# A change to a kernel

A Trainium2 kernel in Tile for eight cores. Each change is traced through the code before it is run; then its result is given, and at the end why.

## The inputs

From the reference program:

~~~python
D_MODEL = 2048
BATCH = 1
SEQ = 256
DEPTH = 1
N_MEM = 256
MLSTM_WIDTH = D_MODEL // 2
MLSTM_HEADS = 4
MLSTM_HEAD_DIM = MLSTM_WIDTH // MLSTM_HEADS
MLSTM_CHUNK = 64
CONV_WIDTH = 4
ATTN_WIDTH = D_MODEL - MLSTM_WIDTH
ATTN_HEAD_DIM = 128
ATTN_HEADS = ATTN_WIDTH // ATTN_HEAD_DIM
DILATED_PATTERNS = ((128, 1), (512, 4), (2048, 16))
ATTN_BLOCK = 128
REL_BUCKETS = 32
REL_MAX_DISTANCE = 2048
XATTN_HEADS = 4
XATTN_HEAD_DIM = D_MODEL // XATTN_HEADS
FFN_HIDDEN = -(-8 * D_MODEL // (3 * 256)) * 256
DEEPNORM_ALPHA = (2 * DEPTH) ** 0.25
DEEPNORM_BETA = (8 * DEPTH) ** -0.25
LN_EPS = 1e-5
IN_SPLITS = (MLSTM_WIDTH, MLSTM_WIDTH, MLSTM_WIDTH, MLSTM_WIDTH, MLSTM_HEADS, MLSTM_HEADS,
             ATTN_WIDTH, ATTN_WIDTH, ATTN_WIDTH)
IN_WIDTH = sum(IN_SPLITS)
kernel_name = "hymba_mlstm_dilated_attn_deepnorm"
_drawn_inputs = setup_float32
def setup_float32(seed: int = 0) -> dict:
    key = jax.random.key(0)
    ks = jax.random.split(key, 24)
    nrm = lambda k, shape, scale: jax.random.normal(k, shape, jnp.float32) * scale
    beta = DEEPNORM_BETA
    col_scales = (1.0, 1.0, beta, 1.0, 1.0, 1.0, 1.0, 1.0, beta)
    col_scale = jnp.concatenate([jnp.full((n,), s, jnp.float32) for n, s in zip(IN_SPLITS, col_scales)])
    x = nrm(ks[0], (BATCH, SEQ, D_MODEL), 1.0)
    mem = nrm(ks[1], (BATCH, N_MEM, D_MODEL), 1.0)
    w_in = nrm(ks[2], (DEPTH, D_MODEL, IN_WIDTH), D_MODEL ** -0.5) * col_scale
    forget_init = jnp.tile(jnp.linspace(3.0, 6.0, MLSTM_HEADS, dtype=jnp.float32)[None], (DEPTH, 1))
    gate_b = jnp.concatenate([nrm(ks[3], (DEPTH, MLSTM_HEADS), 0.1),
                              forget_init + nrm(ks[4], (DEPTH, MLSTM_HEADS), 0.1)], axis=-1)
    conv_w = nrm(ks[5], (DEPTH, CONV_WIDTH, 2 * MLSTM_WIDTH), CONV_WIDTH ** -0.5)
    conv_b = nrm(ks[6], (DEPTH, 2 * MLSTM_WIDTH), 0.02)
    mh_g = 1.0 + nrm(ks[7], (DEPTH, MLSTM_WIDTH), 0.02)
    rel_bias = nrm(ks[8], (REL_BUCKETS, ATTN_HEADS), 0.5)
    w_out = nrm(ks[9], (DEPTH, D_MODEL, D_MODEL), D_MODEL ** -0.5) * beta
    xq = nrm(ks[10], (DEPTH, D_MODEL, D_MODEL), D_MODEL ** -0.5)
    xk = nrm(ks[11], (DEPTH, D_MODEL, D_MODEL), D_MODEL ** -0.5)
    xv = nrm(ks[12], (DEPTH, D_MODEL, D_MODEL), D_MODEL ** -0.5) * beta
    xo = nrm(ks[13], (DEPTH, D_MODEL, D_MODEL), D_MODEL ** -0.5) * beta
    w1 = nrm(ks[14], (DEPTH, D_MODEL, FFN_HIDDEN), D_MODEL ** -0.5)
    w3 = nrm(ks[15], (DEPTH, D_MODEL, FFN_HIDDEN), D_MODEL ** -0.5)
    w2 = nrm(ks[16], (DEPTH, FFN_HIDDEN, D_MODEL), FFN_HIDDEN ** -0.5) * beta
    ln_g = 1.0 + nrm(ks[17], (DEPTH, 3, D_MODEL), 0.02)
    ln_b = nrm(ks[18], (DEPTH, 3, D_MODEL), 0.02)
    return {"x": x, "mem": mem, "w_in": w_in, "gate_b": gate_b, "conv_w": conv_w, "conv_b": conv_b,
            "mh_g": mh_g, "rel_bias": rel_bias, "w_out": w_out, "xq": xq, "xk": xk, "xv": xv,
            "xo": xo, "w1": w1, "w3": w3, "w2": w2, "ln_g": ln_g, "ln_b": ln_b}
def setup_float32(seed=0):
    import zlib
    import numpy as np
    out = dict(_drawn_inputs(seed))
    spreads = {}
    factors = {'conv_b': 8.0, 'mh_g': 8.0, 'rel_bias': 3.089}
    for name, (base, spread) in spreads.items():
        noise = np.random.default_rng([zlib.crc32(name.encode()), seed]).standard_normal(out[name].shape)
        drawn = base * np.exp(spread * noise) if base else spread * noise
        out[name] = __import__('jax').numpy.asarray(drawn.astype(out[name].dtype))
    for name, factor in factors.items():
        out[name] = (out[name] * factor).astype(out[name].dtype)
    return out
def setup_inputs():
    return {k: jnp.asarray(v).astype(jnp.bfloat16) for k, v in setup_float32(0).items()}
~~~

## The kernel

This version passes the check below. Parts that the changes do not touch are left out, as marked.

~~~python
import math
# ... lines 2 to 7 stand in the diff
ACT = mybir.ActivationFunctionType
AX = mybir.AxisListType
ALPHA = 2.0 ** 0.25
EPS = 1e-5
GROUPS = [list(range(8))]
ALL8 = ("core_a", "core_b", "hbm")
def input_shard_spec():
    return {
        "rel_bias": (None, ALL8),
        "w_out": (None, None, ALL8),
        "xk": (None, None, ALL8),
        "xv": (None, None, ALL8),
        "xo": (None, None, ALL8),
        "w1": (None, None, ALL8),
        "w3": (None, None, ALL8),
        "w2": (None, ALL8, None),
# ... lines 24 to 29 left out
def _tables():
# ... lines 31 to 42 left out
    maskln = np.where(cnt > 0, np.log(np.maximum(cnt, 1.0)), -30000.0).astype(np.float32)
    uu = np.arange(384)[None, :]
    tri = (p <= uu - 128).astype(np.float32)
    ident = np.eye(128, dtype=np.float32)
    anti = ident[::-1].copy()
    bfc = np.concatenate([ident, anti, tri], axis=1).astype(ml_dtypes.bfloat16)
    return maskln, bfc, onehot.astype(ml_dtypes.bfloat16)
def kernel(tc, ins, outs):
    nc = tc.nc
    out = outs[0]
    pid = nc.partition_id()
    hd = pid // 2
    jj = pid % 2
    f32c_np, bfc_np, onehot_np = _tables()
    f32c_d = nc.inline_tensor(f32c_np, name="c_f32")
    bfc_d = nc.inline_tensor(bfc_np, name="c_bf")
    onehot_d = nc.inline_tensor(onehot_np, name="c_onehot")
    wrow_d = nc.dram_tensor("wrow_scratch", [1, 384], BF)
    from contextlib import ExitStack
    with ExitStack() as es:
        sb = es.enter_context(tc.sbuf_pool(name="sb", bufs=1))
        big = es.enter_context(tc.sbuf_pool(name="big", bufs=1))
        wk = es.enter_context(tc.sbuf_pool(name="wk", bufs=2))
        pacc = es.enter_context(tc.psum_pool(name="pacc", bufs=4))
        ptp = es.enter_context(tc.psum_pool(name="ptp", bufs=2))
        pst = es.enter_context(tc.psum_pool(name="pst", bufs=2))
        def acc(shape, dt=F32):
            return pacc.tile(shape, dt, name="acc", tag="acc")
        def tps(shape, dt=BF):
# ... lines 72 to 162 stand in the diff
            t = pool.tile(shp, F32, name="rs_t")
            nc.vector.tensor_scalar(dst.bitcast(I32), var.bitcast(I32), -0.5, float(0x5F3759DF), op0=ALU.mult, op1=ALU.add)
            for _ in range(2):
                nc.vector.tensor_tensor(t[:], dst, dst, op=ALU.mult)
                nc.vector.scalar_tensor_tensor(t[:], t[:], -0.5, var, op0=ALU.mult, op1=ALU.mult)
                nc.vector.scalar_tensor_tensor(dst, t[:], 1.5, dst, op0=ALU.add, op1=ALU.mult)
# ... lines 169 to 200 stand in the diff
        nc.vector.tensor_copy(wr[:], wr_ps[:])
        nc.gpsimd.dma_start(out=wrow_d[:, :], in_=wr[:])
# ... lines 203 to 256 stand in the diff
        nc.scalar.activation(ab[:], ab[:], ACT.Ln, bias=1.0)
        nlf = mx_.tile([128, 2], F32, name="nlf")
        nc.vector.tensor_scalar(nlf[:], g[:, :, 1], -1.0, 0.0, op0=ALU.mult, op1=ALU.max)
        nc.vector.tensor_tensor(nlf[:], nlf[:], ab[:], op=ALU.add)
        nlfb = mx_.tile([128, 2, 128], F32, name="nlfb")
        ib = mx_.tile([128, 2, 128], F32, name="ib")
        for b in range(2):
            nc.vector.tensor_scalar(nlfb[:, b, :], ones_f[:], nlf[:, b:b + 1], None, op0=ALU.mult)
            nc.vector.tensor_scalar(ib[:, b, :], ones_f[:], g[:, b, 0:1], None, op0=ALU.mult)
# ... lines 266 to 270 left out
        Cb = mx_.tile([128, 256], F32, name="Cb")
        nc.vector.tensor_copy(Cb[:], cps[:, 0:256])
        a_b = mx_.tile([128, 256], F32, name="a_b")
        nc.vector.tensor_tensor(a_b[:], cps[:, 256:512], Cb[:], op=ALU.add)
        Mb = mx_.tile([128, 256], F32, name="Mb")
        nc.vector.tensor_tensor_scan(Mb[:], a_b[:], a_b[:], 0.0, op0=ALU.max, op1=ALU.max)
        negM = mx_.tile([128, 2, 64], F32, name="negM")
        nc.vector.tensor_scalar(
            negM[:], Mb[:].rearrange("p (a b) -> p a b", a=2)[:, :, bass.ds(jj * 64, 64)], -1.0, None, op0=ALU.mult
        )
        zo = mx_.tile([1, 2, 64], F32, name="zo")
        nc.vector.tensor_tensor(
            zo[:], negM[0:1, :, :],
            Cb[0:1, :].rearrange("p (a b) -> p a b", a=2)[:, :, bass.ds(jj * 64, 64)], op=ALU.add
# ... lines 285 to 289 left out
        nc.tensor.matmul(aps[:, 2:3], zo[:].rearrange("p a b -> p (a b)"), ones_f[0:1, 0:1], start=True, stop=True)
        acol = mx_.tile([128, 2], F32, name="acol")
        nc.vector.tensor_tensor(acol[:], aps[:, 0:2], g[:, :, 0], op=ALU.add)
        em = mx_.tile([128, 1], F32, name="em")
        nc.scalar.activation(em[:], aps[:, 2:3], ACT.Exp)
        D = mx_.tile([128, 192], F32, name="D")
        nmf = negM[:].rearrange("p a b -> p (a b)")
        nc.vector.tensor_scalar(D[:, 0:128], nmf, acol[:, 0:1], 0.0, op0=ALU.add, op1=ALU.min)
        nc.vector.tensor_scalar(D[:, 128:192], nmf[:, 64:128], acol[:, 1:2], 0.0, op0=ALU.add, op1=ALU.min)
        nc.scalar.activation(D[:], D[:], ACT.Exp)
        msk = trib[:, bass.ds(jj * 64, 64)]
        nc.vector.tensor_tensor(D[:, 0:64], D[:, 0:64], msk, op=ALU.mult)
# ... lines 302 to 312 stand in the diff
                nc.vector.scalar_tensor_tensor(u[:, t:256], pv[:, 0:256 - t], cols[:, d, 8 - t:9 - t], u[:, t:256], op0=ALU.mult, op1=ALU.add)
            th = mw.tile([128, 256], BF, name="th_k")
# ... lines 315 to 344 stand in the diff
        for d in range(2):
            nc.tensor.matmul(sp[:, 128:192], kmT[:, d, 128:256], qmT[:, d, 64:128], start=(d == 0), stop=(d == 1))
        nc.vector.scalar_tensor_tensor(sw[:, 0, :], sp[:, 0:128], 1.0 / 64.0, D[:, 0:128], op0=ALU.mult, op1=ALU.mult)
        nc.vector.scalar_tensor_tensor(sw[:, 1, 64:128], sp[:, 128:192], 1.0 / 64.0, D[:, 128:192], op0=ALU.mult, op1=ALU.mult)
        nps = acc([128, 257])
        for b in range(2):
            nc.tensor.matmul(nps[:], sw[:, b, :], vm[:, b, :], start=(b == 0), stop=(b == 1))
        bst = mx_.tile([128, 6], F32, name="bst")
        nc.vector.bn_stats(bst[:], nps[:, 0:256])
        mv = mx_.tile([128, 2], F32, name="mv")
        nc.vector.bn_aggr(mv[:], bst[:])
        dn = mx_.tile([128, 4], F32, name="dn")
        nc.vector.tensor_scalar(dn[:, 0:1], nps[:, 256:257], -1.0, None, op0=ALU.mult)
        nc.vector.tensor_tensor(dn[:, 0:1], dn[:, 0:1], nps[:, 256:257], op=ALU.max)
        nc.vector.tensor_tensor(dn[:, 0:1], dn[:, 0:1], em[:], op=ALU.max)
        nc.vector.reciprocal(dn[:, 1:2], dn[:, 0:1])
        nc.vector.tensor_tensor(dn[:, 2:3], dn[:, 1:2], dn[:, 1:2], op=ALU.mult)
        nc.vector.tensor_scalar(dn[:, 2:3], dn[:, 2:3], mv[:, 1:2], EPS, op0=ALU.mult, op1=ALU.add)
        rstd(mx_, dn[:, 3:4], dn[:, 2:3])
        nc.vector.tensor_scalar(dn[:, 3:4], dn[:, 3:4], dn[:, 1:2], 0.5, op0=ALU.mult, op1=ALU.mult)
        hn = mx_.tile([128, 256], F32, name="hn")
        nc.vector.tensor_scalar(hn[:], nps[:, 0:256], mv[:, 0:1], dn[:, 3:4], op0=ALU.subtract, op1=ALU.mult)
        ym = mx_.tile([128, 256], BF, name="ym")
        nc.vector.scalar_tensor_tensor(ym[:], tho[:], 1.0, hn[:], op0=ALU.add, op1=ALU.mult)
        tp = tps([128, 2, 2, 64])
        for e in range(2):
            nc.tensor.transpose(tp[:, e, :, :].rearrange("p a b -> p (a b)"), ym[:, e * 128:(e + 1) * 128], ident)
        for e in range(2):
            nc.vector.tensor_scalar(ysend[:, :, 128 + e * 64:192 + e * 64], tp[:, e, :, :], cols[:, e, 10:11], None, op0=ALU.mult)
        for H in range(2):
# ... lines 375 to 410 stand in the diff
        def norm_stats(l, H, resid, ps):
            xp = wk.tile([128, 2, 2, 128], BF, name="xp")
            nc.vector.scalar_tensor_tensor(xp[:, 0], resid, ALPHA, ps[:], op0=ALU.mult, op1=ALU.add)
            nc.scalar.activation(xp[:, 1], xp[:, 0], ACT.Square)
            sp_ = sps([1, 2, 128])
            for k in range(2):
                nc.tensor.matmul(sp_[:], ones_bf[:, 0:1], xp[:, :, k, :], start=(k == 0), stop=(k == 1))
            st = wk.tile([1, 256], F32, name="st_send")
            nc.vector.tensor_copy(st[:], sp_[:].rearrange("p a b -> p (a b)"))
            gather(f"s{l}{H}", stB[H][:], st[:], "R p f -> S (R p) f")
            return xp
        def norm_apply(l, H, xp):
            mp = sps([128, 2, 128])
            nc.tensor.matmul(mp[:], inv_f[:], stB[H][:], start=True, stop=True)
# ... lines 425 to 427 left out
            nc.vector.tensor_tensor(var[:], ms[:, 0, :], ms[:, 0, :], op=ALU.mult)
            nc.vector.tensor_tensor(var[:], ms[:, 1, :], var[:], op=ALU.subtract)
            nc.vector.tensor_scalar(var[:], var[:], 0.0, EPS, op0=ALU.max, op1=ALU.add)
# ... lines 431 to 434 left out
            nc.vector.tensor_tensor(t[:], t[:], rs[:].unsqueeze(1).broadcast_to([128, 2, 128]), op=ALU.mult)
            xs = sb.tile([128, 2, 128], BF, name=f"xs{l}{H}")
            for k in range(2):
                nc.vector.tensor_scalar(xs[:, k, :], t[:, k, :], cols[:, k, 11 + l:12 + l], cols[:, k, 13 + l:14 + l], op0=ALU.mult, op1=ALU.add)
            gather(f"x{l + 1}{H}", x1All[H], xs[:], "R p a f -> S p R a f")
            return xs
        def stage_wout(H):
            ps = acc([128, 2, 128])
            y = yAll[H]
            for k in range(2):
                i = 0
                for r in range(8):
                    nc.tensor.matmul(ps[:, k, :], wout[:, 8 + r, k * 128:(k + 1) * 128], y[:, r, 0:128], start=(i == 0), stop=False)
                    i += 1
                for h in range(4):
                    for e in range(2):
                        nc.tensor.matmul(
                            ps[:, k, :], wout[:, h * 2 + e, k * 128:(k + 1) * 128],
# ... lines 453 to 455 left out
            return norm_stats(0, H, xres[:, :, H, :], ps)
        def stage_xattn(H):
            x1 = x1All[H]
            qp = acc([128, 4, 64])
            for d in range(4):
                for c in range(16):
                    nc.tensor.matmul(
                        qp[:, d, :], wxq[:, c, d * 128:(d + 1) * 128], x1[:, c // 2, c % 2, bass.ds(jj * 64, 64)],
                        start=(c == 0), stop=(c == 15),
                    )
            qT = lt.tile([128, 4, 64], BF, name="xqT")
# ... lines 467 to 473 stand in the diff
            sm = lt.tile([64, 1], F32, name="x_sm")
            nc.scalar.activation(pr[:], sp_[:], ACT.Exp, bias=mx[:], accum_out=sm[:])
            rc = lt.tile([64, 1], F32, name="x_rc")
            nc.vector.reciprocal(rc[:], sm[:])
            nc.vector.tensor_scalar(pr[:], pr[:], rc[:], None, op0=ALU.mult)
            tp = tps([128, 2, 64])
            for b in range(2):
                nc.tensor.transpose(tp[:, b, :], pr[:, b * 128:(b + 1) * 128], ident[0:64, 0:64])
            pT = lt.tile([128, 2, 64], BF, name="x_pT")
            nc.vector.tensor_copy(pT[:], tp[:])
            op_ = acc([128, 4, 64])
# ... lines 485 to 491 stand in the diff
            nc.scalar.copy(os_[:], op_[:])
            gather(f"o{H}", oAll[H], os_[:], "R p a f -> S p R a f")
        def stage_xo(H, x1s):
            o = oAll[H]
            ps = acc([128, 2, 128])
            for k in range(2):
                i = 0
                for h in range(4):
                    for d in range(4):
                        nc.tensor.matmul(
                            ps[:, k, :], wxo[:, h * 4 + d, k * 128:(k + 1) * 128], o[:, 2 * h:2 * h + 2, d, :],
                            start=(i == 0), stop=(i == 15),
                        )
                        i += 1
            return norm_stats(1, H, x1s[:], ps)
# ... lines 507 to 516 stand in the diff
                                ps[0:m, wi_, t - t0, :], w[:, c, t * 128:t * 128 + m], x2[:, c // 2, c % 2, :],
                                start=(c == 0), stop=(c == 15),
                            )
                parts = [(128, slice(0, 2))] if t0 < 4 else [(128, slice(0, 1)), (64, slice(1, 2))]
                for m, sl in parts:
                    nn = sl.stop - sl.start
                    th = lt.tile([128, 2, 128], BF, name="f_th")
                    nc.scalar.activation(th[0:m, 0:nn], ps[0:m, 0, sl, :], ACT.Tanh, scale=0.5)
                    gg = lt.tile([128, 2, 128], F32, name="f_g")
                    nc.vector.scalar_tensor_tensor(gg[0:m, 0:nn], th[0:m, 0:nn], 1.0, ps[0:m, 0, sl, :], op0=ALU.add, op1=ALU.mult)
                    nc.vector.scalar_tensor_tensor(
                        hT[0:m, t0 + sl.start:t0 + sl.stop, :], gg[0:m, 0:nn], 0.5, ps[0:m, 1, sl, :], op0=ALU.mult, op1=ALU.mult
                    )
            part = lt.tile([128, 8, 16, 16], BF, name="part")
            for q in range(4):
# ... lines 532 to 540 stand in the diff
                src = ps[:].rearrange("p c (s t) -> p c s t", s=8)
                if q % 2 == 0:
                    nc.vector.tensor_copy(dst, src)
                else:
                    nc.scalar.copy(dst, src)
            s = sem_of[f"a{H}"]
            inc = cc.remote_dma_broadcast_einops(
                a2a[H], part[:].rearrange("p s c t -> p s (c t)"), remote_sem=s, rearrange="R p S f -> S p R f"
            )
            cc.wait_inc(s, inc, acquire=[a2a[H]])
        def stage_out(H):
            ps = acc([128, 256])
            for r in range(8):
                nc.tensor.matmul(ps[:], ident, a2a[H][:, r, :], start=(r == 0), stop=(r == 7))
            z = lt.tile([128, 2, 16, 16], BF, name="z")
            x2v = x2All[H].rearrange("p r k t -> p (r k) t")[:, :, bass.ds(pid * 16, 16)]
            nc.vector.scalar_tensor_tensor(z[:, 0], x2v, ALPHA, ps[:].rearrange("p (c t) -> p c t", c=16), op0=ALU.mult, op1=ALU.add)
            nc.scalar.activation(z[:, 1], z[:, 0], ACT.Square)
            sp_ = sps([128, 512])
            nc.tensor.matmul(sp_[:], inv_bf[:], z[:].rearrange("p a c t -> p (a c t)"), start=True, stop=True)
            ms = lt.tile([128, 2, 16], F32, name="z_ms")
            nc.vector.tensor_reduce(ms[:], sp_[:].rearrange("p (a c t) -> p a t c", a=2, c=16), axis=AX.X, op=ALU.add)
            var = lt.tile([128, 16], F32, name="z_var")
            nc.vector.tensor_tensor(var[:], ms[:, 0, :], ms[:, 0, :], op=ALU.mult)
# ... lines 565 to 578 left out
            tp = tps([128, 2, 128])
# ... lines 580 to 584 left out
            dst = out[0, H * 128:(H + 1) * 128, :].flatten().rearrange("(s p f) -> p s f", s=8, f=256)
# ... lines 586 to 588 left out
        for H in range(2):
            stage_xattn(H)
        xp = [stage_xo(H, x1s[H]) for H in range(2)]
        for H in range(2):
# ... lines 593 to 597 left out
~~~

## The check

Each version is built for the chip and then run in the instruction-level simulator with its race detector on. The run must end, and the outputs must be finite and agree with the reference within bounds. A version can fail by a data race, a semaphore race, a deadlock, NaN or inf, wrong values, a read of memory that it has not written, or a refusal by the build. The simulator fills memory that was never written with NaN and refuses most reads of bytes that still belong to an earlier tile. Tile gives a tile its slot at its first write; tiles of one tag take their slots in the order in which the code first writes them, while other ready work may be reordered; a deadlock over slots is found when the kernel is built.

## Change 1, to the kernel above

~~~diff
--- before.py
+++ after.py
@@ -2,6 +2,7 @@
 import numpy as np
 import ml_dtypes
 from concourse import bass, mybir
+from concourse.libnrt import PhysicalAddress, get_dma_mask_from_physical, logical_to_physical_core_id
 BF = mybir.dt.bfloat16
 F32 = mybir.dt.float32
 ALU = mybir.AluOpType
@@ -72,91 +73,119 @@
             return ptp.tile(shape, dt, name="tp", tag="tp")
         def sps(shape, dt=F32):
             return pst.tile(shape, dt, name="st", tag="st")
-        kAll = sb.tile([128, 8, 2, 256], BF, name="kAll")
-        vAll = sb.tile([128, 8, 2, 256], BF, name="vAll")
+        kP = sb.tile([128, 2, 2, 256], BF, name="kP")
+        vP = sb.tile([128, 2, 2, 256], BF, name="vP")
         bufP = [sb.tile([128, 2048], BF, name=f"bufP{H}") for H in range(2)]
         bufQ = [sb.tile([128, 2048], BF, name=f"bufQ{H}") for H in range(2)]
+        bufF = sb.tile([128, 4096], BF, name="bufF")
         stB = [sb.tile([8, 256], F32, name=f"stB{H}") for H in range(2)]
+        rG = sb.tile([128, 4], F32, name="rG")
         yAll = [b[:].rearrange("p (r f) -> p r f", r=8) for b in bufP]
         x1All = [b[:].rearrange("p (r k t) -> p r k t", r=8, k=2) for b in bufP]
         x2All = x1All
         oAll = [b[:].rearrange("p (r d t) -> p r d t", r=8, d=4) for b in bufQ]
         a2a = [b[:].rearrange("p (r f) -> p r f", r=8) for b in bufQ]
-        kflat = kAll[:].rearrange("p r a f -> p (r a f)")
-        fin = [kflat[:, H * 2048:(H + 1) * 2048].rearrange("p (r f) -> p r f", r=8) for H in range(2)]
-        shared = [t[:] for t in (kAll, vAll, *bufP, *bufQ, *stB)]
-        names = ["k", "v"] + [f"{n}{H}" for n in ("y", "s0", "x1", "o", "s1", "x2", "a", "f") for H in range(2)]
+        fin = [bufF[:, H * 2048:(H + 1) * 2048].rearrange("p (r f) -> p r f", r=8) for H in range(2)]
+        rM = bufF[:, 0:2316]
+        shared = [t[:] for t in (kP, vP, bufF, rG, *bufP, *bufQ, *stB)]
+        names = ["m1", "m2", "m3", "m4", "k", "v"]
+        names += [f"{n}{H}" for n in ("y", "s0", "x1", "o", "s1", "x2", "a", "f") for H in range(2)]
         cc = es.enter_context(tc.collective(replica_groups=GROUPS, shared_outs=shared, sems=len(names)))
         sem_of = dict(zip(names, cc.sems))
         def gather(key, dst, src, pattern):
             inc = cc.remote_dma_broadcast_einops(dst, src, remote_sem=sem_of[key], repeat=pattern)
             cc.wait_inc(sem_of[key], inc, acquire=[dst])
+        def pair_send(key, moves, acquire, to_self=False):
+            sem = sem_of[key]
+            incs = set()
+            for arm in tc.SwitchCoreId([mybir.EngineType.Pool], n=128):
+                rank = arm.logical % 8
+                inc = 0
+                for to in (rank ^ 1, rank) if to_self else (rank ^ 1,):
+                    phys = logical_to_physical_core_id(arm.logical - rank + to, arm.node_id_4)
+                    pa = PhysicalAddress.from_phys(phys, node_id=arm.node_id_4)
+                    mask = get_dma_mask_from_physical(int(arm) % 128, phys)
+                    for dst, src in moves(rank % 2):
+                        cc.remote_dma(dst, src, remote_sem=sem, pid=pa.pnc, routing_id=pa.rid, dma_engine_mask=mask)
+                        inc += bin(mask).count("1")
+                incs.add(inc)
+            (inc,) = incs
+            cc.wait_inc(sem, inc, acquire=acquire)
         x_d = ins["x"][0]
         mem_d = ins["mem"][0]
         wi = ins["w_in"][0]
-        xr = big.tile([128, 2, 2048], BF, name="xr", offset=45312)
-        for H in range(2):
-            nc.sync.dma_start(out=xr[:, H, :], in_=x_d[H * 128:(H + 1) * 128, :])
         bfc = sb.tile([128, 640], BF, name="bfc")
-        nc.gpsimd.dma_start(out=bfc[:], in_=bfc_d[:, :])
+        nc.scalar.dma_start(out=bfc[:], in_=bfc_d[:, :])
         ident = bfc[:, 0:128]
         anti = bfc[:, 128:256]
         trib = bfc[:, 384:512]
+        xr = big.tile([128, 2, 1024], BF, name="xr", offset=28800)
+        for H in range(2):
+            nc.sync.dma_start(out=xr[:, H, :], in_=x_d[H * 128:(H + 1) * 128, bass.ds(jj * 1024, 1024)])
+        def wload(name, src, cols, n, **kw):
+            chunks = src.shape[0] // 128
+            t = big.tile([128, chunks, cols], BF, name=name, **kw)
+            v = src.rearrange("(c p) f -> p c f", p=128)
+            for i in range(n):
+                sl = slice(i * chunks // n, (i + 1) * chunks // n)
+                nc.sync.dma_start(out=t[:, sl, :], in_=v[:, sl, :])
+            return t
+        def half(name, col, cols, n, **kw):
+            return wload(name, wi[bass.ds(jj * 1024, 1024), col if isinstance(col, slice) else bass.ds(col, cols)], cols, n, **kw)
+        wkm = half("wkm", hd * 256 + 1024, 256, 2, offset=0)
+        wqm = half("wqm", hd * 256, 256, 1, offset=4096)
+        wg = half("wg", slice(4096, 4104), 8, 1, offset=28672)
+        rows = sb.tile([15, 256], BF, name="rows")
+        cw, cb = ins["conv_w"][0], ins["conv_b"]
+        nc.scalar.dma_start(out=rows[0:4, :], in_=cw[:, bass.ds(hd * 256, 256)])
+        nc.scalar.dma_start(out=rows[4:5, :], in_=cb[:, bass.ds(hd * 256, 256)])
+        nc.scalar.dma_start(out=rows[5:9, :], in_=cw[:, bass.ds(hd * 256 + 1024, 256)])
+        nc.scalar.dma_start(out=rows[9:10, :], in_=cb[:, bass.ds(hd * 256 + 1024, 256)])
+        nc.scalar.dma_start(out=rows[10:11, :], in_=ins["mh_g"][:, bass.ds(hd * 256, 256)])
+        nc.scalar.dma_start(out=rows[11:13, :], in_=ins["ln_g"][0, 0:2, bass.ds(pid * 256, 256)])
+        nc.scalar.dma_start(out=rows[13:15, :], in_=ins["ln_b"][0, 0:2, bass.ds(pid * 256, 256)])
         onehot = sb.tile([32, 384], BF, name="onehot")
         nc.gpsimd.dma_start(out=onehot[:], in_=onehot_d[:, :])
         relb = sb.tile([32, 1], BF, name="relb")
         nc.gpsimd.dma_start(out=relb[:], in_=ins["rel_bias"][:, :])
         gb = sb.tile([1, 8], BF, name="gb")
-        nc.gpsimd.dma_start(out=gb[:], in_=ins["gate_b"][:, :])
-        rows = sb.tile([15, 256], BF, name="rows")
-        cw, cb = ins["conv_w"][0], ins["conv_b"]
-        nc.gpsimd.dma_start(out=rows[0:4, :], in_=cw[:, bass.ds(hd * 256, 256)])
-        nc.gpsimd.dma_start(out=rows[4:5, :], in_=cb[:, bass.ds(hd * 256, 256)])
-        nc.gpsimd.dma_start(out=rows[5:9, :], in_=cw[:, bass.ds(hd * 256 + 1024, 256)])
-        nc.gpsimd.dma_start(out=rows[9:10, :], in_=cb[:, bass.ds(hd * 256 + 1024, 256)])
-        nc.gpsimd.dma_start(out=rows[10:11, :], in_=ins["mh_g"][:, bass.ds(hd * 256, 256)])
-        nc.gpsimd.dma_start(out=rows[11:13, :], in_=ins["ln_g"][0, 0:2, bass.ds(pid * 256, 256)])
-        nc.gpsimd.dma_start(out=rows[13:15, :], in_=ins["ln_b"][0, 0:2, bass.ds(pid * 256, 256)])
-        rows2 = sb.tile([32, 128], BF, name="rows2")
-        nc.gpsimd.dma_start(out=rows2[0:16, :], in_=ins["ln_g"][0, 2, :].rearrange("(c p) -> c p", p=128))
-        nc.gpsimd.dma_start(out=rows2[16:32, :], in_=ins["ln_b"][0, 2, :].rearrange("(c p) -> c p", p=128))
+        nc.scalar.dma_start(out=gb[:], in_=ins["gate_b"][:, :])
         maskln = sb.tile([128, 256], F32, name="maskln")
         nc.gpsimd.dma_start(out=maskln[:], in_=f32c_d[:, :])
+        wqa = half("wqa", hd * 256 + 4104, 256, 1, offset=8192)
+        wka = half("wka", hd * 256 + 5128, 256, 1, offset=12288)
+        wva = half("wva", hd * 256 + 6152, 256, 1, offset=16384)
+        wvm = half("wvm", hd * 256 + 2048, 256, 1, offset=20480)
+        wom = half("wom", hd * 256 + 3072, 256, 1, offset=24576)
+        memr = big.tile([128, 2, 2048], BF, name="memr", offset=41216)
+        memv = mem_d.rearrange("(b p) f -> p b f", p=128)
+        for b in range(2):
+            nc.sync.dma_start(out=memr[:, b, :], in_=memv[:, b, :])
+        wxk = wload("wxk", ins["xk"][0], 256, 2, offset=57600)
+        wxv = wload("wxv", ins["xv"][0], 256, 2, offset=65792)
+        xo_r = sb.tile([128, 2, 256], BF, name="xo_r")
+        nc.sync.dma_start(out=xo_r[:], in_=x_d[:, bass.ds(pid * 256, 256)].rearrange("(b p) f -> p b f", p=128))
+        rows2 = sb.tile([32, 128], BF, name="rows2")
+        nc.sync.dma_start(out=rows2[0:16, :], in_=ins["ln_g"][0, 2, :].rearrange("(c p) -> c p", p=128))
+        nc.sync.dma_start(out=rows2[16:32, :], in_=ins["ln_b"][0, 2, :].rearrange("(c p) -> c p", p=128))
+        wout = wload("wout", ins["w_out"][0], 256, 4, offset=73984)
+        wxq = wload("wxq", ins["xq"][0][:, bass.ds(hd * 512, 512)], 512, 8, offset=82176)
+        wxo = wload("wxo", ins["xo"][0], 256, 4, offset=98560)
+        ones_bf = sb.tile([128, 128], BF, name="ones_bf")
+        nc.vector.memset(ones_bf[:], 1.0)
+        half_bf = sb.tile([1, 128], BF, name="half_bf")
+        nc.vector.memset(half_bf[:], 0.5)
+        inv_bf = sb.tile([128, 128], BF, name="inv_bf")
+        nc.vector.memset(inv_bf[:], 1.0 / 2048.0)
+        ones_f = sb.tile([128, 128], F32, name="ones_f")
+        nc.vector.memset(ones_f[:], 1.0)
+        inv_f = sb.tile([8, 128], F32, name="inv_f")
+        nc.vector.memset(inv_f[:], 1.0 / 2048.0)
         Tf = sb.tile([128, 512], F32, name="Tf")
-        nc.scalar.copy(Tf[:, 0:384], bfc[:, 256:640])
-        nc.scalar.copy(Tf[:, 384:512], ident)
+        nc.vector.tensor_copy(Tf[:, 0:384], bfc[:, 256:640])
+        nc.vector.tensor_copy(Tf[:, 384:512], ident)
         T = Tf[:, 0:384]
         identf = Tf[:, 384:512]
-        def wload(name, src, cols, **kw):
-            t = big.tile([128, 16, cols], BF, name=name, **kw)
-            v = src.rearrange("(c p) f -> p c f", p=128)
-            n = 4 if cols > 256 else (2 if cols > 128 else 1)
-            for i in range(n):
-                sl = slice(i * 16 // n, (i + 1) * 16 // n)
-                nc.sync.dma_start(out=t[:, sl, :], in_=v[:, sl, :])
-            return t
-        wqa = wload("wqa", wi[:, bass.ds(pid * 128 + 4104, 128)], 128, offset=0)
-        wka = wload("wka", wi[:, bass.ds(pid * 128 + 5128, 128)], 128, offset=4096)
-        wva = wload("wva", wi[:, bass.ds(pid * 128 + 6152, 128)], 128, offset=8192)
-        wg = wload("wg", wi[:, 4096:4104], 8, offset=45056)
-        wkm = wload("wkm", wi[:, bass.ds(hd * 256 + 1024, 256)], 256, offset=12288)
-        wqm = wload("wqm", wi[:, bass.ds(hd * 256, 256)], 256, offset=20480)
-        wvm = wload("wvm", wi[:, bass.ds(hd * 256 + 2048, 256)], 256, offset=28672)
-        wom = wload("wom", wi[:, bass.ds(hd * 256 + 3072, 256)], 256, offset=36864)
-        memr = big.tile([128, 2, 2048], BF, name="memr", offset=53504)
-        nc.sync.dma_start(out=memr[:], in_=mem_d.rearrange("(b p) f -> p b f", p=128))
-        wxk = wload("wxk", ins["xk"][0], 256, offset=61696)
-        wxv = wload("wxv", ins["xv"][0], 256, offset=69888)
-        wout = wload("wout", ins["w_out"][0], 256, offset=86272)
-        wxq = wload("wxq", ins["xq"][0][:, bass.ds(hd * 512, 512)], 512, offset=45312)
-        ones_bf = sb.tile([128, 128], BF, name="ones_bf")
-        nc.gpsimd.memset(ones_bf[:], 1.0)
-        inv_bf = sb.tile([128, 128], BF, name="inv_bf")
-        nc.gpsimd.memset(inv_bf[:], 1.0 / 2048.0)
-        ones_f = sb.tile([128, 128], F32, name="ones_f")
-        nc.gpsimd.memset(ones_f[:], 1.0)
-        inv_f = sb.tile([8, 128], F32, name="inv_f")
-        nc.gpsimd.memset(inv_f[:], 1.0 / 2048.0)
         I32 = mybir.dt.int32
         def rstd(pool, dst, var):
             shp = list(var.shape)
@@ -169,32 +198,26 @@
         mxs = es.enter_context(ExitStack())
         mx_ = mxs.enter_context(tc.sbuf_pool(name="mx", bufs=1))
         mw = mxs.enter_context(tc.sbuf_pool(name="mw", bufs=2))
-        xT = big.tile([128, 16, 2, 132], BF, name="xT", offset=94464)
-        nc.gpsimd.memset(xT[:, :, 0, 0:4], 0.0)
+        xT = big.tile([128, 8, 2, 132], BF, name="xT", offset=32896)
+        nc.vector.memset(xT[:, :, 0, 0:4], 0.0)
         for H in range(2):
-            for g in range(2):
-                tp = tps([128, 8, 128])
-                for i in range(8):
-                    c = g * 8 + i
-                    nc.tensor.transpose(tp[:, i, :], xr[:, H, c * 128:(c + 1) * 128], ident)
-                if g == 0:
-                    nc.vector.tensor_copy(xT[:, g * 8:g * 8 + 8, H, 4:132], tp[:])
-                else:
-                    nc.scalar.copy(xT[:, g * 8:g * 8 + 8, H, 4:132], tp[:])
-        nc.gpsimd.tensor_copy(xT[:, :, 1, 0:4], xT[:, :, 0, 128:132])
-        xOwn = big.tile([128, 16, 2, 64], BF, name="xOwn", offset=102912)
-        nc.vector.tensor_copy(xOwn[:], xT[:, :, :, bass.ds(jj * 64 + 4, 64)])
-        xres = sb.tile([128, 2, 2, 128], BF, name="xres")
-        nc.gpsimd.tensor_copy(xres[:], xT[:, bass.ds(pid * 2, 2), :, 4:132])
+            tp = tps([128, 8, 128])
+            for i in range(8):
+                nc.tensor.transpose(tp[:, i, :], xr[:, H, i * 128:(i + 1) * 128], ident)
+            if H == 0:
+                nc.vector.tensor_copy(xT[:, :, H, 4:132], tp[:])
+            else:
+                nc.scalar.copy(xT[:, :, H, 4:132], tp[:])
+        nc.vector.tensor_copy(xT[:, :, 1, 0:4], xT[:, :, 0, 128:132])
+        xW = big.tile([128, 2, 8, 2, 64], BF, name="xW", offset=37120)
+        place = (jj, 1 - jj)
+        for s in range(2):
+            nc.vector.tensor_copy(xW[:, s], xT[:, :, :, bass.ds(place[s] * 64 + 4, 64)])
         cols = sb.tile([128, 2, 15], F32, name="cols")
         tp = tps([128, 2, 16])
         for k in range(2):
             nc.tensor.transpose(tp[:, k, 0:15], rows[:, k * 128:(k + 1) * 128], ident[0:15, 0:15])
         nc.vector.tensor_copy(cols[:], tp[:, :, 0:15])
-        cols2 = sb.tile([128, 32], F32, name="cols2")
-        tp = tps([128, 32])
-        nc.tensor.transpose(tp[:], rows2[:], ident[0:32, 0:32])
-        nc.vector.tensor_copy(cols2[:], tp[:])
         wr_ps = sps([1, 384])
         nc.tensor.matmul(wr_ps[:], relb[:], onehot[:], start=True, stop=True)
         wr = sb.tile([1, 384], BF, name="wr")
@@ -203,54 +226,71 @@
         btr = sb.tile([128, 256], BF, name="btr")
         toep = bass.AP(tensor=wrow_d, offset=0, ap=[[1, 128], [1, 256]])
         nc.gpsimd.dma_start(out=btr[:], in_=toep)
-        qaT = mx_.tile([128, 256], BF, name="qaT")
-        kaT = mx_.tile([128, 256], BF, name="kaT")
-        for w, dst, sc in ((wqa, qaT, 128.0 ** -0.5), (wka, kaT, 1.0)):
-            ps = acc([128, 2, 128])
-            for c in range(16):
-                nc.tensor.matmul(ps[:], w[:, c, :], xT[:, c, :, 4:132], start=(c == 0), stop=(c == 15))
-            nc.scalar.activation(dst[:], ps[:].rearrange("p a b -> p (a b)"), ACT.Copy, scale=sc)
-        va = mx_.tile([128, 2, 128], BF, name="va")
-        ps = acc([128, 2, 128])
-        for b in range(2):
-            for c in range(16):
-                nc.tensor.matmul(ps[:, b, :], xT[:, c, b, 4:132], wva[:, c, :], start=(c == 0), stop=(c == 15))
-        nc.scalar.copy(va[:], ps[:])
+        sM = mx_.tile([128, 2316], BF, name="sM")
+        own = mx_.tile([128, 1292], BF, name="own")
+        LK, LQ, LA, LV, LVM, LO, LEND = 0, 512, 780, 1292, 1548, 2060, 2316
+        OQ, OA, OV, OO = 0, 268, 780, 1036
+        ps = acc([128, 2, 2, 128])
+        for d in range(2):
+            for c in range(8):
+                nc.tensor.matmul(ps[:, d], wkm[:, c, d * 128:(d + 1) * 128], xT[:, c, :, 4:132], start=(c == 0), stop=(c == 7))
+        nc.scalar.copy(sM[:, LK:LQ], ps[:].rearrange("p d a b -> p (d a b)"))
+        for s in (1, 0):
+            ps = acc([128, 2, 2, 67])
+            for d in range(2):
+                for c in range(8):
+                    nc.tensor.matmul(
+                        ps[:, d], wqm[:, c, d * 128:(d + 1) * 128], xT[:, c, :, bass.ds(place[s] * 64 + 1, 67)],
+                        start=(c == 0), stop=(c == 7),
+                    )
+            dst = sM[:, LQ:LA] if s else own[:, OQ:OA]
+            nc.scalar.copy(dst, ps[:].rearrange("p d a b -> p (d a b)"))
         gps = sps([128, 2, 2])
         gbv = gb[:].rearrange("p (a b) -> p a b", a=2)[:, :, bass.ds(hd, 1)]
         for b in range(2):
-            nc.tensor.matmul(gps[:, b, :], ones_bf[0:1, :], gbv, start=True, stop=False)
-            for c in range(16):
+            for c in range(8):
                 rhs = wg[:, c, :].rearrange("p (a b) -> p a b", a=2)[:, :, bass.ds(hd, 1)]
-                nc.tensor.matmul(gps[:, b, :], xT[:, c, b, 4:132], rhs, start=False, stop=(c == 15))
+                nc.tensor.matmul(gps[:, b, :], xT[:, c, b, 4:132], rhs, start=(c == 0), stop=False)
+            nc.tensor.matmul(gps[:, b, :], half_bf[:], gbv, start=False, stop=True)
+        sG = mx_.tile([128, 4], F32, name="sG")
+        nc.vector.tensor_copy(sG[:], gps[:].rearrange("p a b -> p (a b)"))
+        pair_send("m1", lambda j: [(rM[:, LK:LA], sM[:, LK:LA]), (rG[:], sG[:])], [rM[:, LK:LA], rG[:]])
+        for s in (1, 0):
+            ps = acc([128, 2, 2, 128])
+            for i, w in enumerate((wqa, wka)):
+                for c in range(8):
+                    nc.tensor.matmul(
+                        ps[:, i], w[:, c, bass.ds(place[s] * 128, 128)], xT[:, c, :, 4:132], start=(c == 0), stop=(c == 7)
+                    )
+            dst = (sM[:, LA:LV] if s else own[:, OA:OV]).rearrange("p (i t) -> p i t", i=2)
+            src = ps[:].rearrange("p i a b -> p i (a b)")
+            nc.scalar.activation(dst[:, 0], src[:, 0], ACT.Copy, scale=128.0 ** -0.5)
+            nc.scalar.copy(dst[:, 1], src[:, 1])
+        ps = acc([128, 2, 2, 128])
+        for s in (1, 0):
+            for b in range(2):
+                for c in range(8):
+                    nc.tensor.matmul(
+                        ps[:, s, b], xT[:, c, b, 4:132], wva[:, c, bass.ds(place[s] * 128, 128)], start=(c == 0), stop=(c == 7)
+                    )
+            dst = sM[:, LV:LVM] if s else own[:, OV:OO]
+            nc.scalar.copy(dst, ps[:, s].rearrange("p a b -> p (a b)"))
+        pair_send("m2", lambda j: [(rM[:, LA:LVM], sM[:, LA:LVM])], [rM[:, LA:LVM]])
+        ps = acc([128, 2, 256])
+        for b in range(2):
+            for c in range(8):
+                nc.tensor.matmul(ps[:, b], xT[:, c, b, 4:132], wvm[:, c, :], start=(c == 0), stop=(c == 7))
+        nc.scalar.copy(sM[:, LVM:LO], ps[:].rearrange("p a b -> p (a b)"))
+        pair_send("m3", lambda j: [(rM[:, LVM:LO], sM[:, LVM:LO])], [rM[:, LVM:LO]])
+        ps = acc([128, 2, 256])
+        for s in (1, 0):
+            for c in range(8):
+                nc.tensor.matmul(ps[:, s], xW[:, s, c].rearrange("p a b -> p (a b)"), wom[:, c, :], start=(c == 0), stop=(c == 7))
+            nc.scalar.copy(sM[:, LO:LEND] if s else own[:, OO:OO + 256], ps[:, s])
+        pair_send("m4", lambda j: [(rM[:, LO:LEND], sM[:, LO:LEND])], [rM[:, LO:LEND]])
+        ysend = mx_.tile([128, 2, 256], BF, name="ysend")
         g = mx_.tile([128, 2, 2], F32, name="g")
-        nc.vector.tensor_copy(g[:], gps[:])
-        ysend = mx_.tile([128, 2, 256], BF, name="ysend")
-        for H in range(2):
-            n = 128 * (H + 1)
-            off = 256 - n
-            ps = acc([128, 256])
-            nc.tensor.matmul(ps[:, 0:n], qaT[:, H * 128:(H + 1) * 128], kaT[:, 0:n], start=True, stop=False)
-            nc.tensor.matmul(ps[:, 0:n], anti, btr[:, off:256], start=False, stop=True)
-            s = mw.tile([128, 256], F32, name="att_s")
-            nc.vector.tensor_tensor(s[:, 0:n], ps[:, 0:n], maskln[:, off:256], op=ALU.add)
-            mx = mw.tile([128, 1], F32, name="att_mx")
-            nc.vector.tensor_reduce(mx[:], s[:, 0:n], axis=AX.X, op=ALU.max, negate=True)
-            pr = mw.tile([128, 256], BF, name="att_p")
-            sm = mw.tile([128, 1], F32, name="att_sm")
-            nc.scalar.activation(pr[:, 0:n], s[:, 0:n], ACT.Exp, bias=mx[:], accum_out=sm[:])
-            rc = mw.tile([128, 1], F32, name="att_rc")
-            nc.vector.reciprocal(rc[:], sm[:])
-            nc.vector.tensor_scalar(pr[:, 0:n], pr[:, 0:n], rc[:], None, op0=ALU.mult)
-            tp = tps([128, 2, 128])
-            for b in range(H + 1):
-                nc.tensor.transpose(tp[:, b, :], pr[:, b * 128:(b + 1) * 128], ident)
-            pT = mw.tile([128, 2, 128], BF, name="att_pT")
-            nc.vector.tensor_copy(pT[:, 0:H + 1, :], tp[:, 0:H + 1, :])
-            yps = acc([128, 128])
-            for b in range(H + 1):
-                nc.tensor.matmul(yps[:], va[:, b, :], pT[:, b, :], start=(b == 0), stop=(b == H))
-            nc.scalar.copy(ysend[:, H, 0:128], yps[:])
+        nc.vector.tensor_tensor(g[:].rearrange("p a b -> p (a b)"), sG[:], rG[:], op=ALU.add)
         ab = mx_.tile([128, 2], F32, name="ab")
         nc.scalar.activation(ab[:], g[:, :, 1], ACT.Abs)
         nc.scalar.activation(ab[:], ab[:], ACT.Exp, scale=-1.0)
@@ -302,11 +342,12 @@
         nc.vector.tensor_tensor(D[:, 128:192], D[:, 128:192], msk, op=ALU.mult)
         kmT = mx_.tile([128, 2, 256], BF, name="kmT")
         qmT = mx_.tile([128, 2, 128], BF, name="qmT")
+        kf = mx_.tile([128, 2, 256], F32, name="kf")
+        nc.vector.tensor_tensor(kf[:].rearrange("p a b -> p (a b)"), sM[:, LK:LQ], rM[:, LK:LQ], op=ALU.add)
+        qf = mx_.tile([128, 2, 2, 67], F32, name="qf")
+        nc.vector.tensor_tensor(qf[:].rearrange("p d a b -> p (d a b)"), own[:, OQ:OA], rM[:, LQ:LA], op=ALU.add)
         for d in range(2):
-            ps = acc([128, 2, 128])
-            for c in range(16):
-                nc.tensor.matmul(ps[:], wkm[:, c, d * 128:(d + 1) * 128], xT[:, c, :, 4:132], start=(c == 0), stop=(c == 15))
-            pv = ps[:].rearrange("p a b -> p (a b)")
+            pv = kf[:, d, :]
             u = mw.tile([128, 256], F32, name="conv_k")
             nc.vector.tensor_scalar(u[:], pv, cols[:, d, 8:9], cols[:, d, 9:10], op0=ALU.mult, op1=ALU.add)
             for t in (1, 2, 3):
@@ -315,30 +356,54 @@
             nc.scalar.activation(th[:], u[:], ACT.Tanh, scale=0.5)
             nc.vector.scalar_tensor_tensor(kmT[:, d, :], th[:], 1.0, u[:], op0=ALU.add, op1=ALU.mult)
         for d in range(2):
-            ps = acc([128, 2, 67])
-            for c in range(16):
-                nc.tensor.matmul(ps[:], wqm[:, c, d * 128:(d + 1) * 128], xT[:, c, :, bass.ds(jj * 64 + 1, 67)], start=(c == 0), stop=(c == 15))
+            pv = qf[:, d]
             u = mw.tile([128, 2, 64], F32, name="conv_q")
-            nc.vector.tensor_scalar(u[:], ps[:, :, 3:67], cols[:, d, 3:4], cols[:, d, 4:5], op0=ALU.mult, op1=ALU.add)
+            nc.vector.tensor_scalar(u[:], pv[:, :, 3:67], cols[:, d, 3:4], cols[:, d, 4:5], op0=ALU.mult, op1=ALU.add)
             for t in (1, 2, 3):
-                nc.vector.scalar_tensor_tensor(u[:], ps[:, :, 3 - t:67 - t], cols[:, d, 3 - t:4 - t], u[:], op0=ALU.mult, op1=ALU.add)
+                nc.vector.scalar_tensor_tensor(u[:], pv[:, :, 3 - t:67 - t], cols[:, d, 3 - t:4 - t], u[:], op0=ALU.mult, op1=ALU.add)
             th = mw.tile([128, 2, 64], BF, name="th_q")
             nc.scalar.activation(th[:], u[:], ACT.Tanh, scale=0.5)
             nc.vector.scalar_tensor_tensor(qmT[:, d, :].rearrange("p (a b) -> p a b", a=2), th[:], 1.0, u[:], op0=ALU.add, op1=ALU.mult)
+        qkT = mx_.tile([128, 2, 256], BF, name="qkT")
+        nc.vector.tensor_tensor(qkT[:].rearrange("p a b -> p (a b)"), own[:, OA:OV], rM[:, LA:LV], op=ALU.add)
+        qaT, kaT = qkT[:, 0], qkT[:, 1]
+        va = mx_.tile([128, 2, 128], BF, name="va")
+        nc.vector.tensor_tensor(va[:].rearrange("p a b -> p (a b)"), own[:, OV:OO], rM[:, LV:LVM], op=ALU.add)
+        for H in range(2):
+            n = 128 * (H + 1)
+            off = 256 - n
+            ps = acc([128, 256])
+            nc.tensor.matmul(ps[:, 0:n], qaT[:, H * 128:(H + 1) * 128], kaT[:, 0:n], start=True, stop=False)
+            nc.tensor.matmul(ps[:, 0:n], anti, btr[:, off:256], start=False, stop=True)
+            s = mw.tile([128, 256], F32, name="att_s")
+            nc.vector.tensor_tensor(s[:, 0:n], ps[:, 0:n], maskln[:, off:256], op=ALU.add)
+            mx = mw.tile([128, 1], F32, name="att_mx")
+            nc.vector.tensor_reduce(mx[:], s[:, 0:n], axis=AX.X, op=ALU.max, negate=True)
+            pr = mw.tile([128, 256], BF, name="att_p")
+            sm = mw.tile([128, 1], F32, name="att_sm")
+            nc.scalar.activation(pr[:, 0:n], s[:, 0:n], ACT.Exp, bias=mx[:], accum_out=sm[:])
+            rc = mw.tile([128, 1], F32, name="att_rc")
+            nc.vector.reciprocal(rc[:], sm[:])
+            nc.vector.tensor_scalar(pr[:, 0:n], pr[:, 0:n], rc[:], None, op0=ALU.mult)
+            tp = tps([128, 2, 128])
+            for b in range(H + 1):
+                nc.tensor.transpose(tp[:, b, :], pr[:, b * 128:(b + 1) * 128], ident)
+            pT = mw.tile([128, 2, 128], BF, name="att_pT")
+            nc.vector.tensor_copy(pT[:, 0:H + 1, :], tp[:, 0:H + 1, :])
+            yps = acc([128, 128])
+            for b in range(H + 1):
+                nc.tensor.matmul(yps[:], va[:, b, :], pT[:, b, :], start=(b == 0), stop=(b == H))
+            nc.scalar.copy(ysend[:, H, 0:128], yps[:])
         vm = mx_.tile([128, 2, 257], BF, name="vm")
-        nc.gpsimd.memset(vm[:, :, 256:257], 1.0)
-        for b in range(2):
-            ps = acc([128, 256])
-            for c in range(16):
-                nc.tensor.matmul(ps[:], xT[:, c, b, 4:132], wvm[:, c, :], start=(c == 0), stop=(c == 15))
-            nc.scalar.copy(vm[:, b, 0:256], ps[:])
-        ops_ = acc([128, 256])
-        for c in range(16):
-            nc.tensor.matmul(ops_[:], xOwn[:, c, :, :].rearrange("p a b -> p (a b)"), wom[:, c, :], start=(c == 0), stop=(c == 15))
+        nc.vector.memset(vm[:, :, 256:257], 1.0)
+        v2 = lambda t: t.rearrange("p (a b) -> p a b", a=2)
+        nc.vector.tensor_tensor(vm[:, :, 0:256], v2(sM[:, LVM:LO]), v2(rM[:, LVM:LO]), op=ALU.add)
+        of = mx_.tile([128, 256], F32, name="of")
+        nc.vector.tensor_tensor(of[:], own[:, OO:OO + 256], rM[:, LO:LEND], op=ALU.add)
         tho = mx_.tile([128, 256], BF, name="tho")
-        nc.scalar.activation(tho[:], ops_[:], ACT.Tanh, scale=0.5)
+        nc.scalar.activation(tho[:], of[:], ACT.Tanh, scale=0.5)
         sw = mx_.tile([128, 2, 128], BF, name="sw")
-        nc.gpsimd.memset(sw[:, 1, 0:64], 0.0)
+        nc.vector.memset(sw[:, 1, 0:64], 0.0)
         sp = acc([128, 192])
         for d in range(2):
             nc.tensor.matmul(sp[:, 0:128], kmT[:, d, 0:128], qmT[:, d, :], start=(d == 0), stop=(d == 1))
@@ -375,36 +440,42 @@
             gather(f"y{H}", yAll[H], ysend[:, H, :], "R p f -> S p R f")
         mxs.close()
         lt = es.enter_context(tc.sbuf_pool(name="lt", bufs=2, reuse_waits="tile"))
-        memT = big.tile([128, 16, 256], BF, name="memT", offset=78080)
+        memT = big.tile([128, 16, 256], BF, name="memT", offset=49408)
         for b in range(2):
             for gq in range(2):
                 tp = tps([128, 8, 128])
                 for i in range(8):
                     c = gq * 8 + i
                     nc.tensor.transpose(tp[:, i, :], memr[:, b, c * 128:(c + 1) * 128], ident)
-                dst = memT[:, gq * 8:gq * 8 + 8, b * 128:(b + 1) * 128]
-                if gq == 0:
-                    nc.vector.tensor_copy(dst, tp[:])
-                else:
-                    nc.scalar.copy(dst, tp[:])
+                nc.scalar.copy(memT[:, gq * 8:gq * 8 + 8, b * 128:(b + 1) * 128], tp[:])
         ksend = sb.tile([128, 2, 256], BF, name="ksend")
         for d in range(2):
             ps = acc([128, 256])
             for c in range(16):
                 nc.tensor.matmul(ps[:], wxk[:, c, d * 128:(d + 1) * 128], memT[:, c, :], start=(c == 0), stop=(c == 15))
             nc.scalar.copy(ksend[:, d, :], ps[:])
-        gather("k", kAll[:], ksend[:], "R p a f -> S p R a f")
+        pair_send("k", lambda j: [(kP[:, j], ksend[:])], [kP[:]], to_self=True)
         vsend = sb.tile([128, 2, 256], BF, name="vsend")
         for b in range(2):
             ps = acc([128, 256])
             for c in range(16):
                 nc.tensor.matmul(ps[:], memT[:, c, b * 128:(b + 1) * 128], wxv[:, c, :], start=(c == 0), stop=(c == 15))
             nc.scalar.copy(vsend[:, b, :], ps[:])
-        gather("v", vAll[:], vsend[:], "R p a f -> S p R a f")
-        wxo = wload("wxo", ins["xo"][0], 256, offset=94464)
-        w1 = wload("w1t", ins["w1"][0], 704, offset=0)
-        w3 = wload("w3t", ins["w3"][0], 704, offset=22528)
-        w2 = big.tile([128, 6, 2048], BF, name="w2t", offset=61696)
+        pair_send("v", lambda j: [(vP[:, j], vsend[:])], [vP[:]], to_self=True)
+        xres = sb.tile([128, 2, 2, 128], BF, name="xres")
+        tp = tps([128, 2, 2, 128])
+        for k in range(2):
+            for H in range(2):
+                nc.tensor.transpose(tp[:, k, H, :], xo_r[:, H, k * 128:(k + 1) * 128], ident)
+        nc.vector.tensor_copy(xres[:], tp[:])
+        cols2 = sb.tile([128, 32], F32, name="cols2")
+        tp = tps([128, 32])
+        nc.tensor.transpose(tp[:], rows2[:], ident[0:32, 0:32])
+        nc.vector.tensor_copy(cols2[:], tp[:])
+        w1 = wload("w1t", ins["w1"][0], 704, 16, offset=0)
+        w3 = wload("w3t", ins["w3"][0], 704, 16, offset=22528)
+        w2 = big.tile([128, 6, 2048], BF, name="w2t", offset=45056)
+        nc.vector.memset(w2[64:128, 5, :], 0.0)
         for i in range(5):
             nc.sync.dma_start(out=w2[:, i, :], in_=ins["w2"][0][i * 128:(i + 1) * 128, :])
         nc.sync.dma_start(out=w2[0:64, 5, :], in_=ins["w2"][0][640:704, :])
@@ -467,7 +538,7 @@
             nc.scalar.activation(qT[:], qp[:], ACT.Copy, scale=512.0 ** -0.5)
             sp_ = acc([64, 256])
             for d in range(4):
-                nc.tensor.matmul(sp_[:], qT[:, d, :], kAll[:, bass.ds(hd * 2 + d // 2, 1), d % 2, :], start=(d == 0), stop=(d == 3))
+                nc.tensor.matmul(sp_[:], qT[:, d, :], kP[:, d // 2, d % 2, :], start=(d == 0), stop=(d == 3))
             mx = lt.tile([64, 1], F32, name="x_mx")
             nc.vector.tensor_reduce(mx[:], sp_[:], axis=AX.X, op=ALU.max, negate=True)
             pr = lt.tile([64, 256], BF, name="x_p")
@@ -485,7 +556,7 @@
             for d in range(4):
                 for b in range(2):
                     nc.tensor.matmul(
-                        op_[:, d, :], vAll[:, bass.ds(hd * 2 + d // 2, 1), b, (d % 2) * 128:(d % 2) * 128 + 128],
+                        op_[:, d, :], vP[:, d // 2, b, (d % 2) * 128:(d % 2) * 128 + 128],
                         pT[:, b, :], start=(b == 0), stop=(b == 1),
                     )
             os_ = lt.tile([128, 4, 64], BF, name="osend")
@@ -507,10 +578,11 @@
         def stage_ffn(H):
             x2 = x2All[H]
             hT = lt.tile([128, 6, 128], BF, name="hT")
+            nc.vector.memset(hT[64:128, 5, :], 0.0)
             for t0 in (0, 2, 4):
                 ps = acc([128, 2, 2, 128])
-                for wi_, w in ((0, w1), (1, w3)):
-                    for t in (t0, t0 + 1):
+                for t in (t0, t0 + 1):
+                    for wi_, w in ((0, w1), (1, w3)):
                         m = 128 if t < 5 else 64
                         for c in range(16):
                             nc.tensor.matmul(
@@ -532,9 +604,8 @@
                 ps = acc([128, 4, 128])
                 for t in range(4):
                     for kc in range(6):
-                        m = 128 if kc < 5 else 64
                         nc.tensor.matmul(
-                            ps[:, t, :], w2[0:m, kc, (q * 4 + t) * 128:(q * 4 + t + 1) * 128], hT[0:m, kc, :],
+                            ps[:, t, :], w2[:, kc, (q * 4 + t) * 128:(q * 4 + t + 1) * 128], hT[:, kc, :],
                             start=(kc == 0), stop=(kc == 5),
                         )
                 dst = part[:, :, q * 4:(q + 1) * 4, :].rearrange("p s c t -> p c s t")
~~~

### Trace

1. Hunks in the diff's order.
- Imports gain three core-id helpers.
- `kAll`/`vAll` become `kP`/`vP` `[128,2,2,256]`. `bufF` and `rG` are added, `fin` moves to `bufF`, and `rM = bufF[:, 0:2316]`. There are 22 semaphore names where there were 18.
- `pair_send` is new. The `big` offsets are relaid, input projections take half the rows (`jj * 1024`), and loads move between queues.
- `xT` has 8 chunks; `xW` replaces `xOwn`. `xres` and `cols2` are built later.
- Projections write partial sums into `sM`, `own`, `sG`; sends m1 to m4 follow, then sums with `rM`, `rG`. Local attention moves below the convolutions.
- k and v go by `pair_send(..., to_self=True)`. The `w1` and `w3` loads use more pieces.
- Attention reads `kP`/`vP`.
- FFN loops are reordered; the last chunk is zero-padded to 128 rows.

2. Does the `big` layout overlap two live tiles? A half weight is 8*256*2 = 4096 bytes. `wkm` 0, `wqm` 4096, `wqa` 8192, `wka` 12288, `wva` 16384, `wvm` 20480, `wom` 24576 to 28672, `wg` to 28800, `xr` to 32896, `xT` (8*2*132*2 = 4224) to 37120, `xW` to 41216, `memr` to 49408, `memT` to 57600, `wxk` to 65792, `wxv` to 73984, `wout` to 82176, `wxq` to 98560, `wxo` to 106752. These abut exactly. `w1t` 0 to 22528, `w3t` to 45056 and `w2t` to 69632 cover only projection inputs, `memr`, `memT`, `wxk` and part of `wxv`, whose last readers stand earlier in the code. The old region ended at 102912+4096 = 107008, so nothing grows there.

3. Can those waits form a cycle? On the sync queue `wxo` is now issued before `w1t`, into untouched bytes, so only `w1t` and later loads wait for old readers. The first write of `w2t` is `nc.vector.memset(w2[64:128, 5, :], 0.0)`. It waits for the vsend matmuls, which need `memT`, copied by ScalarE, and acc slots. None needs a later VectorE instruction.

4. Do the split projections hold the right columns? Take pid 5: hd=2, jj=1, place=(1,0). Rows 1024 to 2047 of `w_in` meet columns 1024 to 2047 of x in `xT`. The `s=1` pass computes the half of place 0, the peer's; core 4 has place=(0,1), and its `s=0` is place 0. `rM[:, LQ:LA]` on core 4 is therefore the partial for its own queries. For attention, `wqa` starts at hd*256 and place*128 selects column (hd*2+place)*128, the receiver's head. Sizes: 2*2*67 = 268 = LA-LQ; q and k give 512 = LV-LA; v 256; vm 512; o 256, ending at 2316. `own` is 268+512+256+256 = 1292. All agree.

5. Is the gate bias counted twice? Each core adds `half_bf` (0.5) times `gbv`; the pair's sum is one whole bias. The group opens at c=0 and closes with the bias. The second block's start clears bits across the bank but not data, as the Trainium skill's PSUM page states, and block 0 is complete by then.

6. Do PSUM groups interfere? `ps` of `[128,2,2,128]` F32 is 2048 bytes, one bank. In the va and o loops, ScalarE copies `ps[:, 1]` out before PE opens `ps[:, 0]` in that bank. The Trainium skill's PSUM page makes overlap of two engines there an error; it is one tile, and Tile serializes same-bank pairs within a tensor. Every group finishes its eight matmuls before the next starts. In the FFN the order is now (t, wi_), each pair still closing all 16 c first.

7. Semaphores: can a wait be met early? m1 sends two moves to `rank ^ 1` on one semaphore; the peer does the same, and the wait takes the full count, so both moves have landed. For "k", each core sends to the peer and itself, and receives one from each; the wait is on both masks' counts. Each key has its own semaphore, used once. `(inc,) = incs` demands equal counts over all arms; the mask function is not printed, so that stays unknown builder behaviour. Counts in and out agree if a mask's popcount does not depend on direction.

8. Can two cores block each other? Both issue m1 before waiting for m1, then m2 and so on, symmetrically. None of the sends m1 to m4 has data that depends on a receipt: `sM` and `sG` are written only from local matmuls.

9. `bufF` carries `rM` and later `fin`. Can another core's f broadcast land while this core still reads `rM`? A core reaches f only after the all-to-all "a" came from all, behind x2, x1 and y. This core's y follows `ysend`, which follows `ym`. That reads `tho` (rM LO:LEND), `nps` (vm from LVM:LO, `kmT`, `qmT` from LK:LA), and `ysend[:, H, 0:128]` reads LA:LVM. `rG` feeds `g`, and `D` feeds `sw`. Every read is upstream of y, so the semaphore chain orders it.

10. `sM` lies in `mx`, which closes before `lt` opens. Could an outgoing remote read of `sM` be overwritten? In code order the first `lt` writes are in `stage_xattn`, after s0 and x1 from every core; the peer sent those only after its m1 to m4 waits. For the `stage_xattn` writes, that orders the reads.

11. Are `kP` indices right? The sender writes `kP[:, j]` with j its rank parity; the reader takes `kP[:, d // 2, d % 2, :]`, where the old code took row hd*2 + d//2. Same source. `vP` matches likewise.

12. First reads. `hT[64:128,5]` is zeroed by the memset, rows 0 to 63 by the m=64 part at t=5. `w2` chunk 5 has the DMA on 0:64 and the memset on 64:128. `xT[:, :, 0, 0:4]` is zeroed and block 1's prefix is copied after both halves. `xres` comes from `xo_r` as [feature, k, H, token], the old layout. `cols` precedes the convolutions; `cols2` precedes the stages.

13. Operand legality: sums take both inputs from SBUF at partition 0, so the VectorE quadrant warning does not bite. Nothing new on Pool touches PSUM. The transposes write BF tiles from BF inputs. `1 - jj` and dynamic row slices of `wi` are expressions on `pid`; their acceptance is the builder's.

14. Precision: partials are rounded to bf16 before adding; the error is near that of a bf16 projection, and the gates travel in F32. Space: `sb` falls by about 3 KiB and `mx` grows by about 11 KiB; `big` does not grow, and no total can be formed from the printed lines.

15. Weighing. No certain fault was met. Remaining risk is in `pair_send`'s mask counts and in the added bf16 rounding. The riskiest new access is the remote write into `rM` beside the later `fin` broadcast in `bufF`; it is closed by `gather(f"y{H}", yAll[H], ysend[:, H, :], ...)`, which follows all reads of `rM`. The forecast is a pass.

Verdict before the run: it passes the check (chance of passing: 79 in 100).

### Result

The version passed the check.

## Why change 1 passed

A near version deadlocked:

~~~text
concourse.bass_interp.DeadlockException: Deadlock detected!
Tile tp_291 (needed by I-292, InstMatmult from kernel.py::226) is waiting for a slot of tag 'tp' (without tag= or offset=, a tile's tag is its name) of pool 'ptp' (bufs=2); all of that tag's slots are held by tp_266, tp_276.
Tile w2t_237 (needed by I-238, InstMemset from kernel.py::177) is waiting for a slot of tag 'offset=45056 bytes=24576 bufs=1 align_bytes=32' of pool 'big' (bufs=1); live tiles on the bytes of that tag's free slots: memr_170, wxk_173, wxv_176.
[cut]
~~~

From that version to this one:

~~~diff
--- before.py
+++ after.py
@@ -172,11 +172,4 @@
         wxq = wload("wxq", ins["xq"][0][:, bass.ds(hd * 512, 512)], 512, 8, offset=82176)
         wxo = wload("wxo", ins["xo"][0], 256, 4, offset=98560)
-        w1 = wload("w1t", ins["w1"][0], 704, 16, offset=0)
-        w3 = wload("w3t", ins["w3"][0], 704, 16, offset=22528)
-        w2 = big.tile([128, 6, 2048], BF, name="w2t", offset=45056)
-        nc.vector.memset(w2[64:128, 5, :], 0.0)
-        for i in range(5):
-            nc.sync.dma_start(out=w2[:, i, :], in_=ins["w2"][0][i * 128:(i + 1) * 128, :])
-        nc.sync.dma_start(out=w2[0:64, 5, :], in_=ins["w2"][0][640:704, :])
         ones_bf = sb.tile([128, 128], BF, name="ones_bf")
         nc.vector.memset(ones_bf[:], 1.0)
@@ -480,4 +473,11 @@
         nc.tensor.transpose(tp[:], rows2[:], ident[0:32, 0:32])
         nc.vector.tensor_copy(cols2[:], tp[:])
+        w1 = wload("w1t", ins["w1"][0], 704, 16, offset=0)
+        w3 = wload("w3t", ins["w3"][0], 704, 16, offset=22528)
+        w2 = big.tile([128, 6, 2048], BF, name="w2t", offset=45056)
+        nc.vector.memset(w2[64:128, 5, :], 0.0)
+        for i in range(5):
+            nc.sync.dma_start(out=w2[:, i, :], in_=ins["w2"][0][i * 128:(i + 1) * 128, :])
+        nc.sync.dma_start(out=w2[0:64, 5, :], in_=ins["w2"][0][640:704, :])
         def norm_stats(l, H, resid, ps):
             xp = wk.tile([128, 2, 2, 128], BF, name="xp")
~~~

The near version broke at the first write of `w2t`. Its bytes, 45056 to 69632, lie on the end of `memr`, on the later `memT` and `wxk`, and on part of `wxv`. Tile gives a slot at the first write, as the check states, so `nc.vector.memset(w2[64:128, 5, :], 0.0)` must wait until the readers of `memr`, `wxk` and `wxv` are done.

In the passing version the memset stands after `pair_send("v", ...)` and the `cols2` copy. The `memr` transposes and the `wxk`/`wxv` matmuls therefore come before it, and none needs its result.

The near version had the loads and the memset right after `wxo`, before any transpose. The message names `w2t_237` waiting on `memr_170, wxk_173, wxv_176`, and `tp_291` waiting while `tp_266` and `tp_276` hold both `tp` slots. Likely link, since the message is cut: `w3t`, whose bytes 22528 to 45056 cover `xT`, was there first written before `xT`, so `nc.vector.memset(xT[:, :, 0, 0:4], 0.0)` and the copy out of the first `tp` had to come behind it. The ScalarE copy of the second also needs `xT`. `memr`'s transposes need `tp` slots too, so `memr` was never released. The build found this, so no program existed to reach a chip.

The trace in hindsight. The forecast was right. Step 3 decided it: it quotes the memset, names the vsend matmuls that it waits for, and ends "None needs a later VectorE instruction". Step 15 ranks `rM` and `fin` as riskiest; the near run points to step 3's place.

Step 6 is false: "Every group finishes its eight matmuls". Each gate group has nine, eight over `c` plus the `half_bf` one. Its conclusion stands. Step 8 speaks of issuing m1, waiting for m1, and then m2. `cc.wait_inc` here only declares the count and holds no engine, so no send waits for an arrival in between; later reads and writes of the `acquire` buffers wait. Step 8's conclusion, that the two cores cannot block each other there, stands.

The recounted offsets, 22 and 18 names, 2316 and 1292 columns agree. Step 10's "first `lt` writes" rests on left-out lines of `norm_apply`; step 7's mask counts rest on an unprinted function, and step 14's rounding was an estimate. The pass settles that the build takes `(inc,) = incs` and `1 - jj`, and that values stay within bounds.

To carry over. When a weight load or memset targets bytes of still-live tiles, check where its first write stands: in the code it must come after the first write of any tile on its bytes that those tiles' last reads need, as they need `xT` and `memT` here.
